# A change to a kernel

A Trainium2 kernel in raw Bass. Each change is traced through the code before it is run; then its result is given, and at the end why.

## The inputs

From the reference program:

~~~python
D_MODEL = 1024
BATCH = 1
SEQ = 256
DEPTH = 2
DEC_BATCH = 8
DEC_SEQ = 4
PAST_LEN = 2048
PAGE_SIZE = 128
D_A = 3 * D_MODEL // 8
A_HEADS = 4
A_HEAD_DIM = D_A // A_HEADS
CHUNK = 128
D_B = 3 * D_MODEL // 8
POOL_WINDOWS = (2, 4, 8, 16)
N_POOL_GROUPS = len(POOL_WINDOWS)
POOL_GD = D_B // N_POOL_GROUPS
MAX_WINDOW = max(POOL_WINDOWS)
POOL_BUF = MAX_WINDOW - 1
D_X = D_MODEL - D_A - D_B
X_HEADS = 4
X_HEAD_DIM = D_X // X_HEADS
N_MEM = 256
D_IN = 2 * D_A + D_B + D_X
D_FF = ((8 * D_MODEL // 3) + 255) // 256 * 256
N_EXPERTS = 8
TOP_K = 2
D_FF_E = 7 * D_MODEL // 2
N_DENSE = (DEPTH + 1) // 2
N_MOE = DEPTH // 2
EPS = 1e-6
kernel_name = "hybrid_gmlp_pool_memxattn_decode_step"
_drawn_inputs = setup_inputs
def setup_inputs(seed: int = 0) -> dict:
    key = jax.random.key(seed)
    ks = iter(jax.random.split(key, 32))
    f32 = jnp.float32
    def nrm(shape, scale):
        return jax.random.normal(next(ks), shape, f32) * scale
    def gain(shape):
        return 1.0 + 0.05 * jax.random.normal(next(ks), shape, f32)
    return {
        "x_prompt": nrm((BATCH, SEQ, D_MODEL), 1.0),
        "x_sample": nrm((DEC_BATCH, DEC_SEQ, D_MODEL), 1.0),
        "mem_prompt": nrm((BATCH, N_MEM, D_MODEL), 1.0),
        "state_pool": nrm((DEPTH, DEC_BATCH, POOL_BUF, D_B), 1.0),
        "cache_mem_k": nrm((DEPTH, DEC_BATCH, N_MEM, X_HEADS, X_HEAD_DIM), 1.0),
        "cache_mem_v": nrm((DEPTH, DEC_BATCH, N_MEM, X_HEADS, X_HEAD_DIM), 1.0),
        "g_mix_norm": gain((DEPTH, D_MODEL)),
        "w_in": nrm((DEPTH, D_MODEL, D_IN), D_MODEL ** -0.5),
        "g_v": gain((DEPTH, D_A)),
        "w_spatial": nrm((DEPTH, A_HEADS, CHUNK, CHUNK), 0.5 * CHUNK ** -0.5),
        "b_spatial": gain((DEPTH, A_HEADS, CHUNK)),
        "w_pool": nrm((DEPTH, N_POOL_GROUPS, POOL_GD, POOL_GD), POOL_GD ** -0.5),
        "s_pool": gain((DEPTH, D_B)),
        "g_mem": gain((DEPTH, D_MODEL)),
        "w_mem_kv": nrm((DEPTH, D_MODEL, 2 * D_X), D_MODEL ** -0.5),
        "g_group": gain((DEPTH, D_MODEL)),
        "w_out": nrm((DEPTH, D_MODEL, D_MODEL), D_MODEL ** -0.5),
        "g_ffn_norm": gain((DEPTH, D_MODEL)),
        "w_dense_gate": nrm((N_DENSE, D_MODEL, D_FF), D_MODEL ** -0.5),
        "w_dense_up": nrm((N_DENSE, D_MODEL, D_FF), D_MODEL ** -0.5),
        "w_dense_down": nrm((N_DENSE, D_FF, D_MODEL), D_FF ** -0.5),
        "w_router": nrm((N_MOE, D_MODEL, N_EXPERTS), D_MODEL ** -0.5),
        "w_moe_gate": nrm((N_MOE, N_EXPERTS, D_MODEL, D_FF_E), D_MODEL ** -0.5),
        "w_moe_up": nrm((N_MOE, N_EXPERTS, D_MODEL, D_FF_E), D_MODEL ** -0.5),
        "w_moe_down": nrm((N_MOE, N_EXPERTS, D_FF_E, D_MODEL), D_FF_E ** -0.5),
        "g_final": gain((D_MODEL,)),
    }
def setup_inputs(seed=0):
    import zlib
    import numpy as np
    out = dict(_drawn_inputs(seed))
    spreads = {}
    factors = {}
    for name, (base, spread) in spreads.items():
        noise = np.random.default_rng([zlib.crc32(name.encode()), seed]).standard_normal(out[name].shape)
        drawn = base * np.exp(spread * noise) if base else spread * noise
        out[name] = __import__('jax').numpy.asarray(drawn.astype(out[name].dtype))
    for name, factor in factors.items():
        out[name] = (out[name] * factor).astype(out[name].dtype)
    return out
~~~

## The kernel

This version passes the check below. Parts that the changes do not touch are left out, as marked.

~~~python
from contextlib import ExitStack
import concourse.bass as bass
import concourse.mybir as mybir
import numpy as np
D, SEQ, DEPTH, NREQ, REQT = 1024, 256, 2, 8, 4
DA = DB = 384
DX, HEADS, HD, NMEM = 256, 4, 64, 256
AH, AHD = 4, 96
WINDOWS, GD, PBUF = (2, 4, 8, 16), 96, 15
FF, NE, FFE = 2816, 8, 3584
EPS = 1e-6
P = 128
KD = D // P
NS = NREQ * REQT
NT = SEQ + NS
ROWS = (P, P, NS)
CW = 2048
RAWS, SPL = 6, 3
KV_CH, Q_CH, CK_CH, UV_CH, CV_CH, WO_CH = 2, 1, 2, 5, 2, 4
MIX_CH = Q_CH + CK_CH + UV_CH + CV_CH + WO_CH
# ... lines 21 to 24 left out
C_UP = DEPTH * KV_CH + MIX_CH
C_DOWN = C_UP + UP_CH
C_MIX1 = C_DOWN + DOWN_CH
C_MOE = C_MIX1 + MIX_CH
# ... lines 29 to 35 left out
FAR = 8192.0
# ... lines 37 to 42 left out
NORMS = 7
N_MEM, N_MIX, N_V, N_A, N_B, N_O, N_FFN = range(NORMS)
# ... lines 45 to 47 left out
def _columns():
    at, n = {}, 0
    for name, width in (("ident", P), ("gains", DEPTH * 4 * KD),
                        ("pool0", 4 * SEQ), ("pool1", 4 * P), ("pool_s", 4 * NS), ("pool_st", 4 * NS),
                        ("bias", DEPTH * 2 * AH), ("fold", HEADS * NS),
                        ("before", P), ("ones", P), ("slots", P), ("router", KD * NE)):
# ... lines 54 to 60 left out
G_MEM, G_MIX, G_GROUP, G_FFN = range(4)
def build(nc, io):
    F, FR, I32 = mybir.dt.float32, mybir.dt.float32r, mybir.dt.int32
    ACT, ALU, AX = mybir.ActivationFunctionType, mybir.AluOpType, mybir.AxisListType
    ctx = ExitStack()
    with ctx:
        sb = lambda n, s, d=F: ctx.enter_context(nc.sbuf_tensor(n, s, d))
        sem = lambda n: ctx.enter_context(nc.semaphore(n))
        raw = sb("raw", [P, RAWS, CW])
        whi = sb("whi", [P, SPL, CW], FR)
        wlo = sb("wlo", [P, SPL, CW], FR)
        const = sb("const", [P, N_CONST])
        ss = sb("ss", [P, NORMS, 3])
# ... lines 74 to 81 stand in the diff
        y_slots = nc.dram_tensor("y_slots", [Y_ROWS + P, D], F, kind="Internal").ap()
        def phase():
            return ExitStack()
        early = phase()
        ph = lambda n, s, d=F: early.enter_context(nc.sbuf_tensor(n, s, d))
        xT = ph("xT", [P, KD, NT])
        hT_hi = ph("hT_hi", [P, KD, NT], FR)
        hT_lo = ph("hT_lo", [P, KD, NT], FR)
# ... lines 90 to 94 left out
        with phase() as second_half:
            ph = lambda n, s, d=F: second_half.enter_context(nc.sbuf_tensor(n, s, d))
# ... lines 97 to 101 left out
        with phase() as room:
            ph = lambda n, s, d=F: room.enter_context(nc.sbuf_tensor(n, s, d))
            qs_hi = ph("qs_hi", [P, 2, NREQ * DIAG], FR)
            qs_lo = ph("qs_lo", [P, 2, NREQ * DIAG], FR)
# ... lines 106 to 117 left out
        sPT = [t[:, :, :].rearrange("p k t -> p (k t)") for t in (hT_hi, hT_lo)]
# ... lines 119 to 122 left out
        xg = stage[:, :, :].rearrange("p a b -> p (a b)").rearrange("p (k t) -> p k t", k=KD)
        prob = xn[:, :, :].rearrange("p a b -> p (a b)")[:, 0:8 * NMEM].rearrange("p (g m) -> p g m", g=8)
        with phase() as room:
            ph = lambda n, s, d=F: room.enter_context(nc.sbuf_tensor(n, s, d))
            HT = ph("HT", [P, NF, 2, NT], FR)
# ... lines 128 to 130 left out
        with phase() as room:
            ph = lambda n, s, d=F: room.enter_context(nc.sbuf_tensor(n, s, d))
            gT_hi = ph("gT_hi", [P, 2, KD, P], FR)
            gT_lo = ph("gT_lo", [P, 2, KD, P], FR)
# ... lines 135 to 137 left out
            eT_hi = ph("eT_hi", [P, 2, 2, P], FR)
            eT_lo = ph("eT_lo", [P, 2, 2, P], FR)
            with phase() as last_half:
                ph2 = lambda n, s, d=F: last_half.enter_context(nc.sbuf_tensor(n, s, d))
                got = ph2("got", [P, 3, D])
            y_rows = ph("y_rows", [P, D])
            y_hi = ph("y_hi", [P, D], FR)
            y_lo = ph("y_lo", [P, D], FR)
            sel = ph("sel", [P, 3, P])
# ... lines 147 to 153 stand in the diff
            left = ph("left", [P, 3, NE])
            mask = ph("mask", [P, 4, NE])
            expo = ph("expo", [P, 3, NE])
            gden = ph("gden", [P, 3])
            gate = ph("gate", [P, 3, NE])
            posm = ph("posm", [P, 3, NE])
# ... lines 160 to 180 left out
        bank = [ctx.enter_context(nc.psum_tensor(f"bank{i}", [P, 512], F)) for i in range(8)]
# ... lines 182 to 184 left out
        ident = C("ident")
# ... lines 186 to 193 left out
        before, ones, slots = C("before"), C("ones"), C("slots")
        router = C("router").rearrange("p (k e) -> p k e", k=KD)
# ... lines 196 to 205 left out
        hi_ready, lo_ready, chunk_used = sem("hi_ready"), sem("lo_ready"), sem("chunk_used")
# ... lines 207 to 214 left out
        x_turned, xT_ok, hx_hi, hx_lo = sem("x_turned"), sem("xT_ok"), sem("hx_hi"), sem("hx_lo")
        sq_out, ssum_out, ss_done, ms_out = sem("sq_out"), sem("ssum_out"), sem("ss_done"), sem("ms_out")
        diag_out, rB_done, rB_out = sem("diag_out"), sem("rB_done"), sem("rB_out")
        act_chain, dve_chain, pool_chain = sem("act_chain"), sem("dve_chain"), sem("pool_chain")
        S = {n: sem(n) for n in (
            "kv_out", "q_out", "qs_out", "kT_done", "kT_out", "sc_done", "max_out", "exp_done", "smax_out",
# ... lines 221 to 227 stand in the diff
            "to_row_out", "from_row_out", "got_added", "zero_set", "left_hi", "left_lo", "xn_blank", "xg_out", "xm_blank", "xm_turned", "ticked", "settled")}
        zero_filled, x_spread, rows_in, y_saved, got_in = (
            sem(n) for n in ("zero_filled", "x_spread", "rows_in", "y_saved", "got_in"))
        stored, final_stored = sem("stored"), sem("final_stored")
        block = ctx.enter_context(nc.Block())
        def fill(eng, rows, n):
            blank = zero.rearrange("p (a d) -> p a d", a=1)
            eng.dma_start(rows.rearrange("r (b d) -> (r b) d", b=4).rearrange("(p a) d -> p a d", p=P),
                          blank.to_broadcast([P, n // 32, D // 4])).then_inc(zero_filled, 16)
# ... lines 237 to 244 stand in the diff
            c, row = c
            if not (isinstance(c, int) and c < RAWS):
                sp.wait_ge(lo_ready, c - RAWS + 1)
            sp.dma_start(raw[:, slot, :], io["stream"][bass.ds(row * P, P), :]).then_inc(raw_full[slot], 16)
        def split_hi(act, c, lap, slot):
            act.wait_ge(raw_full[slot], 16 * lap + 16)
            if not (isinstance(c, int) and c < SPL):
                act.wait_ge(chunk_used, c - SPL + 1)
            nc.scalar.activation(whi[:, slot % SPL, :], raw[:, slot, :], ACT.Copy).then_inc(hi_ready, 1)
        def split_lo(dve, c, slot):
            dve.wait_ge(hi_ready, c + 1)
            nc.vector.tensor_tensor(wlo[:, slot % SPL, :], raw[:, slot, :], whi[:, slot % SPL, :].bitcast(F),
                                    ALU.subtract).then_inc(lo_ready, 1)
        def hi_static(act, *cs):
            for c in cs:
                split_hi(act, c, c // RAWS, c % RAWS)
        def lo_static(dve, *cs):
            for c in cs:
                split_lo(dve, c, c % RAWS)
        def mm3(out, a_hi, a_lo, b_hi, b_lo, start, stop, **kw):
            nc.tensor.matmul(out, a_hi, b_hi, start=start, stop=False, **kw)
            nc.tensor.matmul(out, a_hi, b_lo, start=False, stop=False, **kw)
            return nc.tensor.matmul(out, a_lo, b_hi, start=False, stop=stop, **kw)
# ... lines 268 to 279 left out
        def times(l, ffn):
            return KD * (2 * l + ffn)
        @block.sync
        def _(sp):
# ... lines 284 to 322 left out
            for t in range(3):
                out = io["y_prompt"][t * P:(t + 1) * P, :] if t < 2 else io["y_sample"]
                sp.wait_ge(S["fin_out"], t + 1)
                sp.dma_start(out, xm[0:ROWS[t], t, :]).then_inc(final_stored, 16)
# ... lines 327 to 329 left out
        def _(pool):
            n_chain = [0]
            def link(ins):
                n_chain[0] += 1
                ins.then_inc(pool_chain, 1)
                pool.wait_ge(pool_chain, n_chain[0])
# ... lines 336 to 343 left out
            def power_of_x(u, n):
                for k in range(KD):
                    if u == 1 and k == KD - 1:
                        pool.wait_ge(chunk_used, C_DOWN + DOWN_CH - 1)
# ... lines 348 to 353 left out
                pool.wait_ge(ms_out, u + 1)
# ... lines 355 to 365 left out
            pool.wait_ge(chunk_used, DEPTH * KV_CH)
            zero_pair(qs)
            for l in range(DEPTH):
# ... lines 369 to 391 left out
                pool.wait_ge(chunk_used, C_LAYER[l] + 10)
# ... lines 393 to 399 left out
                if l == 0:
                    pool.wait_ge(S["zero_set"], 2)
                    for n in range(FILLS - 2):
                        pool.wait_ge(chunk_used, C_UP + 1 + n)
# ... lines 404 to 407 left out
            pool.wait_ge(S["xm_out"], 6)
# ... lines 409 to 436 left out
        def _(act):
            n_chain = [0]
            def link(ins):
                n_chain[0] += 1
                ins.then_inc(act_chain, 1)
                act.wait_ge(act_chain, n_chain[0])
# ... lines 443 to 461 left out
            def hi_of_x(l, which, *blocks):
                for k in blocks:
                    nc.scalar.activation(hT_hi[:, k, :], xT[:, k, :], ACT.Copy,
                                         scale=gains[:, l, which, k:k + 1]).then_inc(hx_hi, 1)
            def with_gain(k):
                nc.scalar.activation(xg[:, k, :], xT[:, k, :], ACT.Copy, scale=gains[:, 1, G_FFN, k:k + 1])\
                    .then_inc(S["xg_out"], 1)
            def square_of_x(u, k):
                if k == 0 and u:
                    act.wait_ge(ss_done, u)
                if k == 0:
                    act.wait_ge(S["zero_set"], 2)
                if k > 2:
                    act.wait_ge(ssum_out, (KD - 1) * u + k - 2)
                nc.scalar.activation(sq[:, k % 2, :] if k else ssum[:, 0:NT], xT[:, k, :], ACT.Square).then_inc(sq_out, 1)
            def keep_kv(l):
                act.wait_ge(rstd_ok, 1)
                act.wait_ge(chunk_used, KV_CH * (l + 1))
# ... lines 480 to 508 left out
            for l in range(DEPTH):
# ... lines 510 to 522 left out
                for t in range(3):
                    act.wait_ge(S["v_done"], 3 * l + t + 1)
                    act.wait_ge(rstd_ok, rstd_event(l, E_MIX))
                    last = nc.scalar.activation(vg[0:ROWS[t], t, :], bank[t][0:ROWS[t], 0:DA], ACT.Gelu_apprx_tanh,
                                                scale=rstd[0:ROWS[t], N_MIX, t:t + 1])
# ... lines 528 to 530 left out
                hi_static(act, c0 + 8, c0 + 9)
                act.wait_ge(chunk_used, c0 + 10)
                for t in range(3):
                    last = nc.scalar.activation(ug[0:ROWS[t], t, :], bank[t][0:ROWS[t], 0:DA], ACT.Gelu_apprx_tanh,
                                                scale=rstd[0:ROWS[t], N_MIX, t:t + 1])
                last.then_inc(S["ug_out"], 1)
                hi_static(act, c0 + 10, c0 + 11, c0 + 12)
# ... lines 538 to 549 left out
                act.wait_ge(chunk_used, c0 + 12)
                nc.scalar.activation(os_rows[:, :], bank[6][:, 0:DX], ACT.Copy, scale=rden[:, 8:9])\
                    .then_inc(S["os_rows_out"], 1)
                hi_static(act, c0 + 13)
                turn_hi(l, (2, 3))
                act.wait_ge(S["os_done"], l + 1)
                nc.scalar.activation(ob[0:NS, 2, :], bank[7][0:NS, 0:DX], ACT.Copy).then_inc(S["o_out"], 1)
                act.wait_ge(S["o_out"], l + 1)
                sum_squares(ob, N_O, (2,))
                turn_hi(l, (4, 5))
# ... lines 560 to 588 stand in the diff
                    def silu(f, j):
                        act.wait_ge(S["gp_out"], f + 1)
                        nc.scalar.activation(gs[:, j % 2, :], gs[:, j % 2, :], ACT.Silu).then_inc(S["silu_out"], 1)
                    with nc.scalar.Fori(0, NF // RAWS) as i:
                        for j in range(RAWS):
                            silu(RAWS * i + j, j)
                            at = C_UP + 3 + j
                            split_hi(act, C_UP + 3 + RAWS * i + j, i + at // RAWS, at % RAWS)
                    for f in range(NF // RAWS * RAWS, NF):
                        silu(f, f)
                        hi_static(act, C_UP + 3 + f)
                    for m in range(KD // 2):
                        hi_static(act, C_DOWN + 3 * m + 3)
                        for j in (2 * m, 2 * m + 1):
                            act.wait_ge(S["x_dense"], j + 3)
                            hi_of_x(1, G_MIX, j)
                            square_of_x(1, j)
                            if j % 2 == 0 or m < 3:
                                hi_static(act, C_DOWN + 3 * m + 4 + j % 2)
            act.wait_ge(stored, 16 * (MEM_STORES + LAYER_STORES * DEPTH))
            act.wait_ge(rstd_ok, rstd_event(1, E_FFN))
            for t in range(3):
                if t == 2:
                    act.wait_ge(S["xm_blank"], 1)
                for n in range(2):
                    act.wait_ge(S["xm_turned"], 2 * t + n + 1)
                    nc.scalar.activation(xm[0:ROWS[t], t, n * 512:(n + 1) * 512], bank[ROW_BANKS[2 * t + n]][0:ROWS[t], :],
                                         ACT.Copy, scale=rstd[0:ROWS[t], N_FFN, t:t + 1]).then_inc(S["xm_out"], 1)
            for t in range(3):
                for n in range(2):
                    act.wait_ge(S["rows_turned"], 2 * t + n + 1)
                    nc.scalar.activation(x[0:ROWS[t], t, n * 512:(n + 1) * 512], bank[ROW_BANKS[2 * t + n]][0:ROWS[t], :],
                                         ACT.Copy).then_inc(S["x_rows_out"], 1)
            act.wait_ge(S["rounds_ok"], 1)
            n_rounds = nc.scalar.value_load(rounds[0:1, 0:1], min_val=1, max_val=MAX_ROUNDS)
            with nc.scalar.Fori(0, n_rounds) as r:
# ... lines 625 to 638 left out
                def silu_of(cb, s, extra=0):
                    act.wait_ge(chunk_used, cb + 3 * s - 1 + RAWS * extra)
# ... lines 641 to 645 left out
                def y_left_of(w, cb):
                    act.wait_ge(chunk_used, cb + EXP_CH)
# ... lines 648 to 663 left out
                def expert(e, j, last):
# ... lines 665 to 674 left out
                    if last:
# ... lines 676 to 679 left out
                        act.wait_ge(chunk_used, cb + EXP_CH - 2)
# ... lines 681 to 702 left out
                with nc.scalar.Fori(nc.scalar.snap((1 >> r) * 2), 3) as m:
                    act.wait_ge(chunk_used, cb + (m - 2) - SPL + 1)
# ... lines 705 to 713 left out
                act.wait_ge(chunk_used, cb)
# ... lines 715 to 725 left out
        def _(dve):
            V = nc.vector
            n_chain = [0]
            def link(ins):
                n_chain[0] += 1
                ins.then_inc(dve_chain, 1)
                dve.wait_ge(dve_chain, n_chain[0])
# ... lines 733 to 739 left out
            def turn_lo(l, blocks=range(KD)):
                for k in blocks:
                    dve.wait_ge(turned_hi, KD * l + k + 1)
                    V.scalar_tensor_tensor(out=hT_lo[:, k, :], in0=bank[TURN_BANKS[k % 3]][:, 0:NT],
                                           scalar=gains[:, l, G_GROUP, k:k + 1], in1=hT_hi[:, k, :].bitcast(F),
                                           op0=ALU.mult, op1=ALU.subtract).then_inc(turned_lo, 1)
            def mem_lo_of(l, blocks=range(KD)):
                for k in blocks:
                    dve.wait_ge(mem_hi, KD * l + k + 1)
                    V.scalar_tensor_tensor(out=(hM[1] if l else hT_lo)[:, k, 0:NMEM],
                                           in0=xT[:, k, 0:NMEM], scalar=gains[:, l, G_MEM, k:k + 1],
                                           in1=(hM[0] if l else hT_hi)[:, k, 0:NMEM].bitcast(F),
                                           op0=ALU.mult, op1=ALU.subtract).then_inc(mem_lo, 1)
            def lo_of_x(l, which, *blocks):
                for k in blocks:
                    dve.wait_ge(hx_hi, times(l, which == G_FFN) + k + 1)
                    V.scalar_tensor_tensor(out=hT_lo[:, k, :], in0=xT[:, k, :], scalar=gains[:, l, which, k:k + 1],
                                           in1=hT_hi[:, k, :].bitcast(F), op0=ALU.mult, op1=ALU.subtract).then_inc(hx_lo, 1)
            def mean_of_x(u, n, b):
                dve.wait_ge(ss_done, u + 1)
                V.tensor_scalar(ms[:, n, :], bank[b][:, 0:6].rearrange("p (t a) -> p t a", a=2)[:, :, 0], 1.0 / D, EPS,
                                ALU.mult, ALU.add).then_inc(ms_out, 1)
            def spread_rstd(l, e, n):
                dve.wait_ge(rstd_ok, rstd_event(l, e))
                for t in range(3):
                    last = V.tensor_scalar(diag[:, t * P:t * P + ROWS[t]], ident[:, 0:ROWS[t]], rstd[:, n, t:t + 1], None,
# ... lines 766 to 775 left out
            V.tensor_tensor(wlo[:, 0, 0:CW // 2], raw[:, 0, 0:CW // 2], whi[:, 0, 0:CW // 2].bitcast(F), ALU.subtract)\
# ... lines 777 to 779 left out
            V.tensor_tensor(wlo[:, 0, CW // 2:], raw[:, 0, CW // 2:], whi[:, 0, CW // 2:].bitcast(F), ALU.subtract)\
                .then_inc(lo_ready, 1)
            mem_lo_of(0, (4, 5, 6, 7))
            lo_static(dve, 1)
            mem_lo_of(1)
            lo_static(dve, 2, 3)
            spread_rstd(0, E_MIX, N_MIX)
            for k in range(KD + 1):
# ... lines 788 to 790 left out
                if k:
                    lo_of_x(0, G_MIX, k - 1)
                if k == 1:
                    lo_static(dve, 4)
                if k == 4:
                    keep_rB(1, 4)
            lo_static(dve, 5)
            for l in range(DEPTH):
                c0 = C_LAYER[l]
# ... lines 800 to 807 stand in the diff
                dve.wait_ge(chunk_used, c0 + 3)
                dve.wait_ge(rB_out, 2 * l + 1)
                for f in range(2):
                    V.scalar_tensor_tensor(out=qT[:, f, :], in0=bank[4 + f][:, 0:NT], scalar=HD ** -0.5,
# ... lines 812 to 822 left out
                link(last)
                for f, p in halves:
                    last = V.tensor_tensor(own(qs[1], f, p), sample_q(f, p), own(qs[0], f, p).bitcast(F), ALU.subtract)
                last.then_inc(S["qs_out"], 1)
                lo_static(dve, c0 + 4)
                for n, i in enumerate((2, 3, 0, 1)):
                    dve.wait_ge(S["sc_done"], 4 * l + n + 1)
                    link(V.reduce_max(mx[:, 2 * i:2 * i + 2], bank[4 + i][:, :].rearrange("p (g m) -> p g m", g=2), AX.X))
                    V.tensor_scalar(nmx[:, 2 * i:2 * i + 2], mx[:, 2 * i:2 * i + 2], -1.0, None, ALU.mult)\
                        .then_inc(S["max_out"], 1)
                    if n == 1:
                        lo_static(dve, c0 + 5)
                lo_static(dve, c0 + 6)
                dve.wait_ge(chunk_used, c0 + 5)
                link(V.reduce_max(mx[:, 8:9], bank[3][:, 0:NMEM], AX.X))
                V.tensor_scalar(nmx[:, 8:9], mx[:, 8:9], -1.0, None, ALU.mult).then_inc(S["smax_out"], 1)
                lo_static(dve, c0 + 7)
                dve.wait_ge(S["sexp_done"], l + 1)
                link(V.reciprocal(rden[:, :], den[:, :]))
                lo_static(dve, c0 + 8, c0 + 9)
# ... lines 843 to 875 left out
                for t in range(3):
                    dve.wait_ge(S["mix_done"], 3 * l + t + 1)
                    r = ROWS[t]
# ... lines 879 to 885 left out
                for t in range(3):
                    r = ROWS[t]
# ... lines 888 to 895 left out
                lo_static(dve, c0 + 13)
# ... lines 897 to 899 left out
                lo_static(dve, c0 + 14)
                turn_lo(l, (7,))
                lo_static(dve, c0 + 15)
                def mixed(k):
                    if k == 0:
                        dve.wait_ge(chunk_used, c0 + 14)
                    if k >= 4:
                        dve.wait_ge(S["block_done"], 4 * l + k - 3)
                    V.tensor_tensor(xT[:, k, :], xT[:, k, :], bank[(2, 3, 4, 5, 6, 7, 0, 1)[k]][:, 0:NT], ALU.add)\
                        .then_inc(S["x_mixed"], 1)
                    dve.wait_ge(S["x_mixed"], KD * l + k + 1)
# ... lines 911 to 923 stand in the diff
                    spread_rstd(0, E_FFN, N_FFN)
                    keep_rB(2, 1)
                    dve.wait_ge(stored, 16 * (MEM_STORES + LAYER_STORES))
                    dve.wait_ge(rB_out, 2)
                    def hidden(f, j, split):
                        dve.wait_ge(chunk_used, C_UP + 1 + f)
# ... lines 930 to 938 left out
                        V.tensor_tensor(rows[:, bass.ds(f * 2 * NT + NT, NT)], us[:, j % 2, :], hi.bitcast(F), ALU.subtract)\
                            .then_inc(S["H_out"], 1)
                        split()
                    dve.sem_inc(S["x_dense"], 2)
                    with V.Fori(0, NF // RAWS) as i:
                        for j in range(RAWS):
                            hidden(RAWS * i + j, j, lambda: split_lo(dve, C_UP + 3 + RAWS * i + j, (C_UP + 3 + j) % RAWS))
                    for f in range(NF // RAWS * RAWS, NF):
                        hidden(f, f, lambda: lo_static(dve, C_UP + 3 + f))
                    for m in range(KD // 2):
                        lo_static(dve, C_DOWN + 3 * m + 3)
                        for j in (2 * m, 2 * m + 1):
                            if j % 2:
                                dve.wait_ge(chunk_used, C_DOWN + 3 * m + 3)
                            else:
                                dve.wait_ge(S["yT_done"], m + 1)
                            V.tensor_tensor(xT[:, j, :], xT[:, j, :], bank[6 + j % 2][:, 0:NT], ALU.add)\
                                .then_inc(S["x_dense"], 1)
                            lo_of_x(1, G_MIX, j)
                            if j % 2 == 0 or m < 3:
                                lo_static(dve, C_DOWN + 3 * m + 4 + j % 2)
            dve.wait_ge(stored, 16 * (MEM_STORES + LAYER_STORES * DEPTH))
            V.memset(logits[:, :, :], 0.0)
            V.memset(mask[:, :, :], 0.0)
# ... lines 963 to 979 stand in the diff
            for t in range(3):
                r = ROWS[t]
                last = V.match_replace(left[0:r, t, :], top[0:r, t, :], logits[0:r, t, :], NEVER)
            link(last)
# ... lines 984 to 988 left out
            for t0, t1, r in ((0, 2, P), (2, 3, NS)):
                last = V.tensor_scalar(posm[0:r, t0:t1, :], mask[0:r, t0:t1, :], FAR, -FAR, ALU.mult, ALU.add)
            link(last)
            dve.wait_ge(S["pos_done"], 1)
            for t0, t1, r in ((0, 2, P), (2, 3, NS)):
                last = V.tensor_tensor(posm[0:r, t0:t1, :], posm[0:r, t0:t1, :],
                                       bank[1][0:r, P_AT + t0 * NE:P_AT + t1 * NE].rearrange("p (t e) -> p t e", e=NE), ALU.add)
            link(last)
            link(V.reduce_max(cmax[:, :], bank[1][0:1, P_AT + 3 * NE:P_AT + 4 * NE], AX.X))
            V.tensor_scalar(over[:, 0:1], cmax[:, :], float(P), 1.0, ALU.is_gt, ALU.add)
            link(V.tensor_scalar(over[:, 1:2], cmax[:, :], float(2 * P), None, ALU.is_gt))
            V.tensor_tensor(rounds[:, :], over[:, 0:1], over[:, 1:2], ALU.add).then_inc(S["rounds_ok"], 1)
            def select(e):
                for t in range(3):
                    last = V.tensor_scalar(sel[:, t, :], slots[:, :], posm[:, t, e:e + 1], None, ALU.is_equal)
                last.then_inc(S["sel_out"], 1)
            select(0)
            for t in range(3):
                last = V.tensor_tensor(key[:, t, :], posm[:, t, :], base[:, :], ALU.add)
            link(last)
            link(V.tensor_tensor(key[:, :, :], key[:, :, :], mask[:, 0:3, :], ALU.mult))
            for t in range(3):
                last = V.max(best[:, t, :], key[:, t, :])
            link(last)
            for j in range(2):
                last = V.tensor_scalar(to_row[:, j, :], best[:, :, j], -1.0, None, ALU.add)
            last.then_inc(S["to_row_out"], 1)
            dve.wait_ge(rstd_ok, rstd_event(1, E_FFN))
            for t0, t1, r in ((0, 2, P), (2, 3, NS)):
# ... lines 1018 to 1023 stand in the diff
            with V.Fori(0, n_rounds) as r:
                def regs(e):
                    q = V.snap(r * NE + e)
                    return q, V.snap(r * (NE - 1) + e), V.snap(q * EXP_CH + (C_MOE + 2)), V.snap(q * STEPS)
# ... lines 1028 to 1034 left out
                def choose():
# ... lines 1036 to 1038 left out
                    for t in range(3):
                        last = V.tensor_tensor(spot[:, t, :], posm[:, t, :], shelf[:, :], ALU.add)
                    settle(last)
                def choices(j):
                    V.tensor_tensor(weigh[:, j, :, :], pick[:, j, :, :], gate[:, :, :], ALU.mult)
                    V.tensor_tensor(stand[:, j, :, :], pick[:, j, :, :], spot[:, :, :], ALU.mult)
                    settle(V.tensor_tensor(place[:, j, :, :], pick[:, j, :, :], posm[:, :, :], ALU.mult))
# ... lines 1046 to 1088 left out
                def y_right_of(w, cb):
                    dve.wait_ge(chunk_used, cb + EXP_CH)
                    dve.wait_ge(y_saved, w * 16 + 16)
                    V.tensor_copy(y_rows[:, 512:D], bank[7][:, :]).then_inc(S["y_out"], 1)
                def y_lo_of():
                    for n in range(2):
                        dve.wait_ge(S["y_hi_out"], r * 2 + n + 1)
                        V.tensor_tensor(y_lo[:, n * 512:(n + 1) * 512], bank[6 + n][:, :],
                                        y_hi[:, n * 512:(n + 1) * 512].bitcast(F), ALU.subtract).then_inc(S["y_last_out"], 1)
# ... lines 1098 to 1216 left out
        def _(pe):
            T = nc.tensor
# ... lines 1219 to 1251 left out
            def spread_rstd(n_th, b):
                pe.wait_ge(diag_out, n_th)
                T.matmul(bank[b][:, 0:NT], ones, diag[:, :], start=True, stop=True).then_inc(rB_done, 1)
# ... lines 1255 to 1270 left out
            for l in range(DEPTH):
                for k in range(KD):
# ... lines 1273 to 1282 left out
                    if k % 4 == 3:
                        m.then_inc(chunk_used, 1)
# ... lines 1285 to 1297 left out
            for l in range(DEPTH):
                c0 = C_LAYER[l]
                def queries(k):
                    if k == 0:
                        arrived(c0 + 2)
                    pe.wait_ge(hx_lo, times(l, 0) + k + 1)
# ... lines 1304 to 1306 left out
                    if k == KD - 1:
                        m.then_inc(chunk_used, 1)
# ... lines 1309 to 1332 left out
                for c in (0, 1):
# ... lines 1334 to 1340 left out
                    m.then_inc(chunk_used, 1)
# ... lines 1342 to 1344 left out
                m.then_inc(chunk_used, 1)
# ... lines 1346 to 1353 left out
                m.then_inc(chunk_used, 1)
# ... lines 1355 to 1357 left out
                m.then_inc(chunk_used, 1)
# ... lines 1359 to 1364 left out
                m.then_inc(chunk_used, 1)
# ... lines 1366 to 1368 left out
                m.then_inc(chunk_used, 1)
# ... lines 1370 to 1411 left out
                def sample_values(c):
# ... lines 1413 to 1419 left out
                    m.then_inc(chunk_used, 1)
# ... lines 1421 to 1446 left out
                def project(k, *ds):
                    for d in ds:
                        c = c0 + 12 + d // 4 * 2 + k // 4
                        m = mm3(bank[(2, 3, 4, 5, 6, 7, 0, 1)[d]][:, 0:NT], blk(whi, c, 4 * (k % 4) + d % 4),
                                blk(wlo, c, 4 * (k % 4) + d % 4), hT_hi[:, k, :], hT_lo[:, k, :], k == 0, k == KD - 1)
                    return m
                def project_left(k):
# ... lines 1454 to 1458 left out
                    if k % 4 == 3:
                        m.then_inc(chunk_used, 1)
# ... lines 1461 to 1466 left out
                m.then_inc(chunk_used, 1)
# ... lines 1468 to 1473 left out
                pe.sem_inc(chunk_used, 1)
                def first_up(k):
                    if k == 0:
                        arrived(C_UP)
                    pe.wait_ge(hx_lo, times(l, 1) + k + 1)
                    for w in range(2):
                        m = mm3(bank[2 + w][:, 0:NT], blk(whi, C_UP, 2 * k + w), blk(wlo, C_UP, 2 * k + w), hT_hi[:, k, :],
                                hT_lo[:, k, :], k == 0, k == KD - 1)
                    if k == KD - 1:
# ... lines 1483 to 1492 stand in the diff
                    (route if l else first_up)(k)
                if l == 0:
                    sums_of_x(0, 0)
                    def up(f, j, middle=None):
                        arrived(C_UP + f)
                        if not isinstance(f, int) or f > 1:
                            pe.wait_ge(S["gp_out"], f - 1)
                        for k in range(KD):
                            if middle and k == 5:
                                middle()
                            for w in range(2):
                                m = mm3(bank[2 + 2 * (j % 2) + w][:, 0:NT], blk(whi, C_UP + j, 2 * k + w),
                                        blk(wlo, C_UP + j, 2 * k + w), hT_hi[:, k, :], hT_lo[:, k, :], k == 0, k == KD - 1)
                        m.then_inc(chunk_used, 1)
                    up(1, 1, lambda: spread_rstd(2, 1))
                    with T.Fori(0, NF // RAWS) as i:
# ... lines 1509 to 1512 left out
                    def down(i, j):
                        pe.wait_ge(S["x_dense"], 4 * i + j + 1)
                        for f in range(NF):
# ... lines 1516 to 1520 left out
                            m = mm3(bank[6 + j % 2][:, 0:NT], blk(whi, C_DOWN + b // 16, b % 16),
                                    blk(wlo, C_DOWN + b // 16, b % 16), HT[:, f, 0, :], HT[:, f, 1, :], f == 0, f == NF - 1)
                            if b % 16 == 15 or (f == NF - 1 and j % 2):
                                m.then_inc(chunk_used, 1)
                        if j % 2 == 0:
                            m.then_inc(S["yT_done"], 1)
                    with T.Fori(0, DOWN_CH // RAWS) as i:
                        for j in range(4):
                            down(i, j)
            sums_of_x(2, 1)
            def row_block(t, n, src):
                for k in range(4 * n, 4 * n + 4):
# ... lines 1533 to 1548 stand in the diff
            T.matmul(counts, before, mask[:, :, :].rearrange("p t e -> p (t e)"), start=True, stop=True)
            for t in range(3):
                last = T.matmul(counts[:, (t + 1) * NE:], ones, mask[:, t:t + 1, :].to_broadcast([P, 3 - t, NE]),
                                start=False, stop=True, skip_group_check=True)
            last.then_inc(S["pos_done"], 1)
            for t in range(3):
                for n in range(2):
                    pe.wait_ge(S["xm_out"], 2 * t + n + 1)
                    row_block(t, n, xT).then_inc(S["rows_turned"], 1)
            pe.wait_ge(S["rounds_ok"], 1)
            n_rounds = T.value_load(rounds[0:1, 0:1], min_val=1, max_val=MAX_ROUNDS)
            with T.Fori(0, n_rounds) as r:
                def regs(e):
                    q = T.snap(r * NE + e)
                    return q, T.snap(r * (NE - 1) + e), T.snap(q * EXP_CH + (C_MOE + 2)), T.snap(q * STEPS)
                def gather(b):
                    for k in range(4 * b, 4 * b + 4):
                        for t in range(3):
                            last = T.matmul(bank[b][:, (k % 4) * P:(k % 4 + 1) * P], xm[:, t, k * P:(k + 1) * P],
                                            sel[:, t, :], start=t == 0, stop=t == 2)
                    last.then_inc(S["gat_done"], 1)
                def turn_rows(b):
                    for k in range(4 * b, 4 * b + 4):
                        last = T.transpose(bank[b][:, (k % 4) * P:(k % 4 + 1) * P], rows_e[:, k * P:(k + 1) * P], ident)
                    last.then_inc(S["gat_done"], 1)
                def turn_sel():
                    for t in range(3):
                        rr = ROWS[t]
                        last = T.transpose(bank[0][:, t * P:t * P + rr], sel[0:rr, t, :], ident[0:rr, 0:rr])
                    last.then_inc(S["selT_done"], 1)
                def gate_up(cb, off, s, half_, j, extra=0):
# ... lines 1580 to 1584 left out
                    m.then_inc(chunk_used, 1)
# ... lines 1586 to 1590 left out
                def down(cb, g0, off, s, extra=0):
# ... lines 1592 to 1598 left out
                    m.then_inc(chunk_used, 1)
# ... lines 1600 to 1658 left out
                pe.wait_ge(S["x_rows_out"], 6)
# ... lines 1660 to 1804 left out
~~~

## The check

Each version is built for the chip and then run in the instruction-level simulator with its race detector on. The run must end, and the outputs must be finite and agree with the reference within bounds. A version can fail by a data race, a semaphore race, a deadlock, NaN or inf, wrong values, a read of memory that it has not written, or a refusal by the build. The simulator fills memory that was never written with NaN and refuses most reads of bytes that still belong to an earlier tile. The race detector takes semaphore waits and drains, with what follows from them, as order. Queue order serves between TensorE's matmuls and transposes, except in the row-tile case below; on another engine it does not order a compute instruction's write after an earlier compute instruction's read, whatever the distance. It also counts as data races, when nothing orders them, two engines on one PSUM bank and 32-partition quadrant, reads included; two matmuls from different row tiles of one tiling mode into one bank and quadrant; and two Pool instructions in which different Q7 cores both read or both write the same 16 partitions, the cores being counted from each operand's start partition. A wait on an engine's compute instruction covers its earlier compute instructions. Most reads of SBUF or PSUM bytes last written under another tensor's name are refused, padding included.

## Change 1, to the kernel above

~~~diff
--- before.py
+++ after.py
@@ -74,8 +74,6 @@
         ms = sb("ms", [P, NORMS, 3])
         rstd = sb("rstd", [P, NORMS, 3])
         half = sb("half", [P, 3])
-        rt_hi = sb("rt_hi", [P, KD, NE], FR)
-        rt_lo = sb("rt_lo", [P, KD, NE], FR)
         junk = sb("junk", [P, D], mybir.dt.bfloat16)
         zero = sb("zero", [P, 256])
         x_slots = nc.dram_tensor("x_slots", [NE * SLOTS, D], F, kind="Internal").ap()
@@ -147,7 +145,6 @@
             selT = ph("selT", [P, NT], FR)
             x = ph("x", [P, 3, D])
             xm = ph("xm", [P, 3, D])
-            logitsT = ph("logitsT", [NE, NT])
             logits = ph("logits", [P, 3, NE])
             top = ph("top", [P, 3, 8])
             nfirst = ph("nfirst", [P, 3])
@@ -221,7 +218,7 @@
             "sexp_done", "v_done", "vg_out", "v_out", "xb_done", "xb_out", "PT_done", "PT_out", "sPT_done",
             "sPT_out", "ug_out", "o_done", "os_rows_out", "os_done", "o_out", "dT_done", "dT_out", "mix_done", "a_out",
             "y_done", "b_out", "op_out", "block_done", "x_mixed", "gp_out", "silu_out", "hf_out", "H_out", "yT_done",
-            "x_dense", "rt_out", "rows_turned", "x_rows_out", "xm_out", "logit_done", "logitT_out", "logit_turned",
+            "x_dense", "rows_turned", "x_rows_out", "xm_out", "logit_done", "logits_in",
             "logit_out", "exp2_out", "pos_in", "pos_done", "rounds_ok", "pos_moved", "sel_out",
             "selT_done", "selT_out", "gat_done", "gat_hi", "gat_lo", "esilu", "eh_out", "eT_done", "eT_hi_out", "eT_out",
             "y_hi_out", "y_out", "y_last_out", "scat_done", "x_added", "fin_out",
@@ -237,8 +234,8 @@
         FILLS = UP_CH // RAWS * RAWS + 2
         MEM_BANKS = (0, 1, 4, 5)
         TURN_BANKS = (0, 1, 6)
-        ROW_BANKS = (3, 4, 5, 6, 7, 2)
-        L_AT, P_AT = 32, 64
+        ROW_BANKS = (5, 6, 7, 2, 3, 4)
+        P_AT = 64
         LAST_ORDER = (0, 2, 1, 3, 4, 5)
         flat = lambda z: z[:, :, :].rearrange("p a b -> p (a b)")
         def load_chunk(sp, c, slot):
@@ -560,29 +557,31 @@
                 hi_static(act, c0 + 14)
                 turn_hi(l, (6, 7))
                 hi_static(act, c0 + 15)
-                for k in range(4):
-                    act.wait_ge(S["x_mixed"], KD * l + k + 1)
-                    square_of_x(2 * l, k)
                 c_next = (C_UP, C_MOE)[l]
-                hi_static(act, c_next)
-                act.wait_ge(chunk_used, c0 + 15)
-                hi_of_x(l, G_FFN, 0, 1, 2, 3)
                 if l:
                     act.wait_ge(stored, 16 * (MEM_STORES + LAYER_STORES * DEPTH))
+                    for k in range(KD):
+                        act.wait_ge(S["x_mixed"], KD * l + k + 1)
+                        with_gain(k)
+                        square_of_x(2 * l, k)
+                        if k in (3, 4):
+                            hi_static(act, c_next + k - 3)
+                else:
                     for k in range(4):
-                        with_gain(k)
-                hi_static(act, c_next + 1)
-                for k in (4, 5, 6):
-                    act.wait_ge(S["x_mixed"], KD * l + k + 1)
-                    square_of_x(2 * l, k)
-                act.wait_ge(chunk_used, c0 + 16)
-                hi_of_x(l, G_FFN, 4, 5, 6)
-                act.wait_ge(S["x_mixed"], KD * l + KD)
-                hi_of_x(l, G_FFN, 7)
-                square_of_x(2 * l, 7)
-                if l:
-                    for k in range(4, KD):
-                        with_gain(k)
+                        act.wait_ge(S["x_mixed"], k + 1)
+                        square_of_x(0, k)
+                    hi_static(act, c_next)
+                    act.wait_ge(chunk_used, c0 + 15)
+                    hi_of_x(l, G_FFN, 0, 1, 2, 3)
+                    hi_static(act, c_next + 1)
+                    for k in (4, 5, 6):
+                        act.wait_ge(S["x_mixed"], k + 1)
+                        square_of_x(0, k)
+                    act.wait_ge(chunk_used, c0 + 16)
+                    hi_of_x(l, G_FFN, 4, 5, 6)
+                    act.wait_ge(S["x_mixed"], KD)
+                    hi_of_x(l, G_FFN, 7)
+                    square_of_x(0, 7)
                 if l == 0:
                     act.sem_inc(y_saved, 16)
                     hi_static(act, C_UP + 2)
@@ -800,8 +799,6 @@
                 dve.wait_ge(S["kT_done"], l + 1)
                 V.tensor_copy(kT[:, :, :].rearrange("p a b -> p (a b)"), bank[2][:, :]).then_inc(S["kT_out"], 1)
                 if l:
-                    link(V.tensor_copy(rt_hi[:, :, :], router))
-                    V.tensor_tensor(rt_lo[:, :, :], router, rt_hi[:, :, :].bitcast(F), ALU.subtract).then_inc(S["rt_out"], 1)
                     mean_of_x(1, N_MIX, 0)
                     spread_rstd(1, E_MIX, N_MIX)
                     keep_rB(3, 1)
@@ -911,13 +908,16 @@
                 for k in range(4):
                     mixed(k)
                 lo_static(dve, (C_UP, C_MOE)[l])
-                lo_of_x(l, G_FFN, 0, 1, 2, 3)
+                if l == 0:
+                    lo_of_x(l, G_FFN, 0, 1, 2, 3)
                 mixed(4)
                 mixed(5)
-                lo_static(dve, (C_UP, C_MOE)[l] + 1)
+                if l == 0:
+                    lo_static(dve, C_UP + 1)
                 mixed(6)
                 mixed(7)
-                lo_of_x(l, G_FFN, 4, 5, 6, 7)
+                if l == 0:
+                    lo_of_x(l, G_FFN, 4, 5, 6, 7)
                 if l == 0:
                     mean_of_x(0, N_FFN, 0)
                     lo_static(dve, C_UP + 2)
@@ -963,17 +963,16 @@
             V.memset(gate[:, :, :], 0.0)
             V.tensor_scalar(base[:, :], slots[:, 0:NE], float(SLOTS), 1.0, ALU.mult, ALU.add)
             V.tensor_scalar(shelf[:, :], slots[:, 0:NE], float(P), None, ALU.mult)
-            V.memset(posm[:, :, :], -FAR)
+            link(V.memset(posm[:, :, :], -FAR))
             dve.wait_ge(S["logit_done"], 1)
-            V.tensor_copy(logitsT[:, :], bank[2][0:NE, 0:NT]).then_inc(S["logitT_out"], 1)
-            mean_of_x(2, N_FFN, 1)
-            dve.wait_ge(S["logit_turned"], 1)
             for t in range(3):
-                last = V.tensor_copy(logits[0:ROWS[t], t, :], bank[1][0:ROWS[t], L_AT + t * NE:L_AT + (t + 1) * NE])
-            link(last)
+                last = V.tensor_copy(logits[0:ROWS[t], t, :], bank[2 + t][0:ROWS[t], 0:NE])
+            last.then_inc(S["logits_in"], 1)
+            dve.wait_ge(S["logits_in"], 1)
             for t in range(3):
                 last = V.max(top[0:ROWS[t], t, :], logits[0:ROWS[t], t, :])
             link(last)
+            mean_of_x(2, N_FFN, 1)
             for t in range(3):
                 last = V.memset(top[0:ROWS[t], t, 2:8], -NEVER)
             link(last)
@@ -1018,6 +1017,7 @@
                 last = V.scalar_tensor_tensor(out=nfirst[0:r, t0:t1], in0=top[0:r, t0:t1, 0], scalar=-1.0,
                                               in1=rstd[0:r, N_FFN, t0:t1], op0=ALU.mult, op1=ALU.mult)
             last.then_inc(S["logit_out"], 1)
+            lo_static(dve, C_MOE + 1)
             dve.sem_inc(S["x_added"], 3)
             dve.wait_ge(S["rounds_ok"], 1)
             n_rounds = V.value_load(rounds[0:1, 0:1], min_val=1, max_val=MAX_ROUNDS)
@@ -1483,10 +1483,11 @@
                         m.then_inc(chunk_used, 1)
                 def route(k):
                     if k == 0:
-                        pe.wait_ge(S["rt_out"], 1)
-                    pe.wait_ge(hx_lo, times(l, 1) + k + 1)
-                    mm3(bank[2][0:NE, 0:NT], rt_hi[:, k, :], rt_lo[:, k, :], hT_hi[:, k, :], hT_lo[:, k, :], k == 0, False)
-                    m = T.matmul(bank[2][0:NE, 0:NT], rt_lo[:, k, :], hT_lo[:, k, :], start=False, stop=k == KD - 1)
+                        pe.wait_ge(S["x_mixed"], KD * l + 3)
+                    pe.wait_ge(S["xg_out"], k + 1)
+                    for t in range(3):
+                        m = T.matmul(bank[2 + t][0:ROWS[t], 0:NE], xg[:, k, t * P:t * P + ROWS[t]], router[:, k, :],
+                                     start=k == 0, stop=k == KD - 1)
                     if k == KD - 1:
                         m.then_inc(S["logit_done"], 1)
                 for k in range(KD):
@@ -1533,16 +1534,9 @@
                     last = T.transpose(bank[ROW_BANKS[2 * t + n]][0:ROWS[t], (k % 4) * P:(k % 4 + 1) * P],
                                        src[:, k, t * P:t * P + ROWS[t]], ident)
                 return last
-            pe.wait_ge(S["xg_out"], 4)
-            row_block(0, 0, xg).then_inc(S["xm_turned"], 1)
-            pe.wait_ge(S["logitT_out"], 1)
-            pe.wait_ge(ms_out, 3)
-            for t in range(3):
-                last = T.transpose(bank[1][0:ROWS[t], L_AT + t * NE:L_AT + (t + 1) * NE], logitsT[:, t * P:t * P + ROWS[t]],
-                                   ident[0:NE, 0:NE])
-            last.then_inc(S["logit_turned"], 1)
-            pe.wait_ge(S["xg_out"], KD)
-            for t, n in ((0, 1), (1, 0), (1, 1), (2, 0), (2, 1)):
+            for t, n in ((0, 0), (0, 1), (1, 0), (1, 1), (2, 0), (2, 1)):
+                if (t, n) == (1, 1):
+                    pe.wait_ge(S["logits_in"], 1)
                 row_block(t, n, xg).then_inc(S["xm_turned"], 1)
             pe.wait_ge(S["pos_in"], 1)
             counts = bank[1][:, P_AT:P_AT + 4 * NE]
~~~

### Trace

1. The diff, in order.
   - `rt_hi`, `rt_lo` and `logitsT` are removed.
   - `rt_out`, `logitT_out` and `logit_turned` leave `S`; `logits_in` joins.
   - `ROW_BANKS` becomes (5,6,7,2,3,4) and `L_AT` goes.
   - ScalarE: layer 1 drops `hi_of_x(l, G_FFN, ...)`, waits `stored` earlier, and runs `with_gain(k)` then `square_of_x(2, k)` per block. `hi_static` of C_MOE and C_MOE+1 comes after k=3 and k=4.
   - VectorE: the `rt_*` split and layer 1 `lo_of_x` go. The posm memset is linked. `logits` is copied from banks 2, 3, 4. `mean_of_x(2, ...)` moves after the max, and `lo_static(dve, C_MOE + 1)` after `logit_out`.
   - TensorE: `route` does three fp32 matmuls per k. The transposed-logits block goes, and one loop does all six row blocks.

2. Are the new matmul operands legal? `xg[:, k, t*P:t*P+ROWS[t]]` is [128,128], [128,128], [128,32]. `router[:, k, :]` is [128,8], and the output is `bank[2+t][0:ROWS[t], 0:8]`. All are fp32, and contraction is over 128 partitions on both sides. The product is x transposed times router, giving rows by experts, the shape of `logits[0:r, t, :]`. Legal.

3. Do the three accumulation groups clear each other? At k=0 each has `start=True`, and the Trainium skill (PSUM page) states that the first matmul clears the bits of one bank in the written quadrants. The groups sit in separate banks 2, 3 and 4. At k=7 all stop. No bits are lost.

4. Are banks 2, 3, 4 free at `route(0)`? `mixed` reads banks (2,3,4,5,6,7,0,1)[k]. `pe.wait_ge(S["x_mixed"], KD * l + 3)` is 11 for l=1, so `mixed(0..2)` have read them. The bank-to-k correspondence makes 3 exactly enough.

5. Does `xg` hold the right bytes? `with_gain(k)` reads `xT[:, k, :]` after `x_mixed` >= 8+k+1 and writes `stage` through `xg`; `route(k)` waits `xg_out` >= k+1. For k=0, 4, 7 the values are 1, 5, 8. The `stored` total is now waited before k=0, so stores from `stage` have ended before the first overwrite. The value is xT times the gain, which is what the hi/lo pair used to sum to. Values stay equivalent.

6. Can the earlier `stored` wait close a cycle? Formerly ScalarE split C_MOE before it; now after. One cycle would be a layer 1 store queued behind a load that needs `lo_ready` of C_MOE, that is, the load of C_MOE+6 or later. The SyncE order is in omitted lines, so this cannot be decided from print. No printed line shows such an order. For C_MOE+1 there is no new cycle: its hi split already followed the `stored` wait.

7. Weight slots. MIX_CH is 1+2+5+2+4 = 14, and layer 1 uses c0+2 to c0+15, so C_MOE = c0+16. `split_hi` of C_MOE waits `chunk_used` >= c0+14; C_MOE+1 waits c0+15. Those counts come from projection matmuls ahead of `route`, so they need nothing from ScalarE's later work. The lo split waits on `hi_ready`, carrying the slot order over. Raw slots of both chunks are kept by the load's `lo_ready` wait.

8. Can ScalarE and VectorE block each other? VectorE does `mixed(0..3)`, then lo of C_MOE, then `mixed(4)`. ScalarE does blocks 0..3, then hi of C_MOE, then waits `x_mixed` 13. Hi of C_MOE needs `x_mixed` only to 12. Squares wait `ssum_out` 15 at k=3, 16 at k=4 and 19 at k=7, the same counts as before, each supplied from earlier squares. No cycle.

9. Does delaying lo of C_MOE+1 stall anything? Before it VectorE waits for `logit_done`, `ss_done` 3, `pos_done` and `rstd_ok`. TensorE reaches these through `route`, `sums_of_x(2, 1)`, six row blocks and counts; no printed wait there needs C_MOE+1. The first banks to be reused are covered next.

10. Row blocks. (0,0), (0,1), (1,0) go to banks 5, 6, 7, last read by `mixed(3..5)`. `route(7)` waited `xg_out` 8, hence `x_mixed` 16. (1,1), (2,0), (2,1) go to banks 2, 3, 4, which VectorE reads into `logits`. `pe.wait_ge(S["logits_in"], 1)` stands before (1,1). The increment is on the third copy, and a wait on it covers the first two. The conflict is closed. ScalarE reads by the same `ROW_BANKS` index, and the second pass waits `xm_out` per block. The set is still banks 2..7, and `pe.wait_ge(S["x_rows_out"], 6)` covers all; MoE lines before it are omitted.

11. Bank 1. The removed `pe.wait_ge(ms_out, 3)` protected the mean read. The next printed TensorE write there is `counts`, after `pos_in`. The mask for `pos_in` is derived from the top values, and VectorE runs `mean_of_x` before the `top` memset and its link. The mean read precedes the increment if `pos_in` comes from VectorE, or from any engine fed by its later results. `sums_of_x(2, 1)` itself follows `x_mixed` 16.

12. Same-engine hazards on VectorE. The `logits` memset precedes copies into the same bytes. The old round trip through TensorE ordered them; now `link(V.memset(posm...))` waits for the chain and covers the earlier memsets. Copies to max are ordered by `dve.wait_ge(S["logits_in"], 1)`. Max to the `top[..., 2:8]` memset is ordered by `link(last)`. `logits_in` is raised once, so each wait has one meeting increment.

13. Do lost `hx_hi`/`hx_lo` increments starve a wait? `times(1, 1)` used 24..32; printed users are only `lo_of_x` and `route`, both changed. `ssum`, `xT` and `hT` are not otherwise altered. The early memsets of `logits`, `mask` and `gate` lost the `hx_hi` wait, but `mixed(7)` waits `block_done` 8, covering the projection, and `turn_lo` has waited on ScalarE's turns. `stored` also stands ahead of them.

14. Does TensorE see `router` loaded? It lies in `const` beside `ident` and `gains`. VectorE and ScalarE read that tensor before the results TensorE waits on; the load lines are omitted.

15. Weighing: nothing printed is certain to fail. The remaining doubts are hidden SyncE order and hidden overlays. The riskiest new access is the row transpose into banks 2, 3, 4 against the VectorE logits reads, closed by `logits_in` before (1,1). The forecast is a clean run.

Verdict before the run: it passes the check (chance of passing: 82 in 100).

### Result

The version passed the check. It also gave the right result on a Trainium2 chip.

## Why change 1 passed

A near version failed with a data race:

~~~text
PsumBankConflict: PSUM bank conflict (core 0): PE WRITE(bank3) and the earlier DVE READ(bank3) both use PSUM bank 3, partitions 0-31, and nothing orders them: the earlier instruction is DVE instruction #401 and engine PE is only synchronized with DVE instructions through #400.
Prior Instruction I-3169 : DVE TensorTensor wait:S[x_mixed]>=9 out=[dt.float32@xT_set+288:[[2304, 128], [1, 288]]] in=[dt.float32@xT_set+288:[[2304, 128], [1, 288]], dt.float32@bank3_set:[[512, 128], [1, 288]]] op=AluOpType.add  update:S[x_mixed]++1
[cut]
~~~

From that version to this one:

~~~diff
--- before.py
+++ after.py
@@ -964,5 +964,5 @@
             V.tensor_scalar(base[:, :], slots[:, 0:NE], float(SLOTS), 1.0, ALU.mult, ALU.add)
             V.tensor_scalar(shelf[:, :], slots[:, 0:NE], float(P), None, ALU.mult)
-            V.memset(posm[:, :, :], -FAR)
+            link(V.memset(posm[:, :, :], -FAR))
             dve.wait_ge(S["logit_done"], 1)
             for t in range(3):
@@ -1483,4 +1483,6 @@
                         m.then_inc(chunk_used, 1)
                 def route(k):
+                    if k == 0:
+                        pe.wait_ge(S["x_mixed"], KD * l + 3)
                     pe.wait_ge(S["xg_out"], k + 1)
                     for t in range(3):
~~~

The easiest place to break is the first `route` matmul. It now starts three accumulations, writing `bank[2 + t]` for t = 0, 1, 2, and those banks were just read by `mixed(0)`, `mixed(1)` and `mixed(2)` on VectorE, by the map `(2, 3, 4, 5, 6, 7, 0, 1)[k]`. The data wait `pe.wait_ge(S["xg_out"], k + 1)` is too weak at k = 0. `with_gain(0)` follows only `x_mixed` >= 9, so it covers the read of bank 2 and neither of the other two. The passing version adds `pe.wait_ge(S["x_mixed"], KD * l + 3)`, which is 11 at l = 1 and covers all three reads.

The near version lacks that line. Its message names a PE write to bank 3 and DVE I-3169, a TensorTensor add that waits `S[x_mixed]>=9` and reads `bank3_set`: this is `mixed(1)`, DVE instruction #401, while PE is synchronized only through #400. The message does not print the PE instruction; it is likely the t = 1 matmul of `route(0)`.

The rule that two engines on one bank and quadrant need an order comes from the check and the message. The Trainium skill's PSUM page says the chip raises an error for such an overlap in time. The later reuse of banks 2, 3 and 4 by row blocks is held by `pe.wait_ge(S["logits_in"], 1)`.

The trace in hindsight. The forecast was right. Step 4 covers the reported fault: it matched banks 2, 3, 4 to `mixed(0..2)` and found the value 11 exactly enough; the near run shows that the `xg_out` wait alone is too weak. Step 13 has a false count, "`times(1, 1)` used 24..32": `times(1, 1)` is 24 and the waits added k + 1, so they ran from 25 to 32. Its conclusion is untouched. Step 15 named the `logits_in` wait as the one closing the riskiest access; no run shown tests its removal, while the near run shows the `x_mixed` wait to be needed. Steps 6, 7, 10, 11 and 14 leaned on left-out lines. The result settles step 6's doubt about a cycle through the earlier `stored` wait, and step 14's about `router`.

To carry over. When a matmul's output moves to several PSUM banks at once, check that its first wait covers the last reader of every one of them; a wait for the first input block may cover only the first bank.
